# A change to a kernel

A Trainium2 kernel in raw Bass. Each change is traced through the code before it is run; then its result is given, and at the end why.

## The inputs

From the reference program:

~~~python
D_MODEL = 1024
BATCH = 1
SEQ = 512
DEPTH = 2
HEAD_DIM = 64
FOURIER_WIDTH = D_MODEL // 4
FOURIER_CH = HEAD_DIM
N_FOURIER_GROUPS = FOURIER_WIDTH // FOURIER_CH
ATTN_WIDTH = D_MODEL // 2
N_Q_HEADS = ATTN_WIDTH // HEAD_DIM
N_KV_HEADS = 2
KV_WIDTH = N_KV_HEADS * HEAD_DIM
MEM_WIDTH = D_MODEL // 4
N_MEM_HEADS = MEM_WIDTH // HEAD_DIM
N_MEM = 256
MIX_WIDTH = FOURIER_WIDTH + ATTN_WIDTH + MEM_WIDTH
IN_WIDTH = FOURIER_WIDTH + ATTN_WIDTH + 2 * KV_WIDTH + MEM_WIDTH
WINDOW = 128
BLOCK = 128
ROPE_THETA = 10000.0
D_FF = -(-8 * D_MODEL // (3 * 256)) * 256
EPS = 1e-6
NEG_INF = -1e30
D_FF_2 = 2816
NORM_EPS = 1e-6
LRU_WIDTH = 512
LRU_HEADS = 8
LRU_HEAD_DIM = LRU_WIDTH // LRU_HEADS
LRU_CONV_WIDTH = 4
LRU_C = 8.0
MLA_HEADS = 8
QK_NOPE_DIM = 64
QK_ROPE_DIM = 32
V_HEAD_DIM = 64
Q_LORA_RANK = 384
KV_LORA_RANK = 256
Q_BLOCK = 128
CONV_CH = 512
CONV_WIDTH = 31
N_BRANCH = 3
IN_A = 2 * LRU_WIDTH
IN_B = Q_LORA_RANK + KV_LORA_RANK + QK_ROPE_DIM
def setup_inputs(seed=0):
    out = dict(first_inputs(seed))
    for name, value in second_inputs(seed + 1).items():
        if name != "x":
            out[name + "_2"] = value
    return out
def setup_inputs(seed=0):
    import zlib
    import numpy as np
    out = dict(_drawn_inputs(seed))
    spreads = {}
    factors = {'sink': 8.0,
     'ffn1_norm_2': 8.0,
     'mix_norm_2': 4.463,
     'lru_conv_b_2': 2.886,
     'lru_b_gate_2': 25.369,
     'q_norm_2': 8.0,
     'kv_norm_2': 8.0,
     'conv_dw_b_2': 20.977,
     'conv_ln_g_2': 64.0,
     'conv_ln_b_2': 64.0,
     'conv_b_out_2': 47.665,
     'ffn2_norm_2': 8.0,
     'final_norm_2': 21.48,
     'b_in_2': 2.826}
    for name, (base, spread) in spreads.items():
        noise = np.random.default_rng([zlib.crc32(name.encode()), seed]).standard_normal(out[name].shape)
        drawn = base * np.exp(spread * noise) if base else spread * noise
        out[name] = __import__('jax').numpy.asarray(drawn.astype(out[name].dtype))
    for name, factor in factors.items():
        out[name] = (out[name] * factor).astype(out[name].dtype)
    return out
~~~

## The kernel

This version passes the check below. Parts that the changes do not touch are left out, as marked.

~~~python
from contextlib import ExitStack
import numpy as np
import concourse.bass as bass
from concourse import mybir
F32 = mybir.dt.float32
F32R = mybir.dt.float32r
I32 = mybir.dt.int32
ALU = mybir.AluOpType
ACT = mybir.ActivationFunctionType
P = 128
DEPTH = 2
SEQ = 512
# ... lines 13 to 18 left out
HEAD = 64
# ... lines 20 to 26 left out
MLA_HEADS = 8
QK = 96
PE_DIM = 32
# ... lines 30 to 32 left out
IN_C = IN_B + Q_RANK + KV_RANK + PE_DIM
# ... lines 34 to 43 left out
PARAM_ROWS = [
    ("g_pre_mix", 8), ("g_mem", 8), ("g_grp", 8), ("g_post_mix", 8), ("g_pre_ffn", 8),
    ("g_post_ffn", 8), ("ffn1_norm", 8), ("mix_norm", 8), ("b_a", 8), ("b_b", 5), ("b_kpe", 1),
# ... lines 47 to 52 left out
    at, columns = 0, {}
# ... lines 54 to 58 left out
    at = -(-at // P) * P
    columns["dw_w"] = (at, P)
    return columns, at // P + DEPTH
def rope_frequencies():
    half1 = HEAD // 2
    f1 = np.exp(np.float32(-np.log(10000.0)) * np.arange(half1, dtype=np.float32) * np.float32(2.0 / HEAD))
# ... lines 65 to 71 stand in the diff
    for r in range(n):
        base, j = r - r % (2 * half), r % (2 * half)
        if j < half:
            m[base + j + half, r] = -1.0
        else:
            m[base + j - half, r] = 1.0
    return m
CONSTS = {}
def constants():
    parts = []
    def add(name, a):
        wide = np.zeros((P, a.shape[1]), np.float32)
        wide[:a.shape[0]] = a
        CONSTS[name] = (sum(p.shape[1] for p in parts), a.shape[1])
        parts.append(wide)
    i = np.arange(P)
# ... lines 88 to 94 stand in the diff
    rot = rotate_half(P, HEAD // 2)
    add("rot_q", rot)
    for j in range(2):
        dup = np.zeros((P, P), np.float32)
        dup[HEAD * j + i % HEAD, i] = 1.0
        add(f"dup{j}", dup)
        add(f"rot_k{j}", dup @ rot)
    n = np.arange(HEAD)
    ang = 2 * np.pi * ((n[:, None] * n[None, :]) % HEAD) / HEAD
    for name, m in (("dft_cos", np.cos(ang) / 8.0), ("dft_sin", -np.sin(ang) / 8.0)):
        add(name, np.kron(np.eye(2), m).astype(np.float32))
    return np.ascontiguousarray(np.concatenate(parts, axis=1).astype(np.float32))
def sequence_dft():
    n = np.arange(SEQ // 2)
    k = np.concatenate([np.arange(0, SEQ, 2), np.arange(1, SEQ, 2)])
    ang = 2 * np.pi * ((n[:, None] * k[None, :]) % SEQ) / SEQ
    return np.ascontiguousarray(
        (np.stack([np.cos(ang), np.sin(ang)], axis=1) / np.sqrt(SEQ)).astype(np.float32))
class Tally:
    wrong = []
    carrier = None
    def __init__(self, eng_name):
        self.eng_name = eng_name
        self.n, self.turn, self.per_turn = {}, None, {}
        self.unit = self.split = self.group = 0
    def apart(self, eng):
        if self.turn is not None:
            eng.sem_inc(self.carrier, 1)
    def one(self, name, by=1):
        self.n[name] = self.n.get(name, 0) + by
        return by
    def now(self, name):
        value = self.n.get(name, 0)
        if self.turn is not None and self.per_turn.get(name, 0):
            value = self.turn * self.per_turn[name] + value
        return value
    def next(self, name, by=1):
        self.one(name, by)
        return self.now(name)
    def turns(self, eng, first, end, per_turn, label):
        start = dict(self.n)
        eng.sem_inc(self.carrier, 1)
        with eng.Fori(first, end) as turn:
            self.per_turn = per_turn
            self.turn = turn
# ... lines 140 to 142 left out
            yield turn
# ... lines 144 to 151 left out
            self.turn = None
# ... lines 153 to 175 left out
def two_blocks(nc, t, out):
# ... lines 177 to 185 left out
    KB = 1024
    ident = place("ident", [P, P])
    ones = place("ones", [P, P])
    rot_pe = place("rot_pe", [P, P])
# ... lines 190 to 204 left out
    cosT = place("cosT", [P, SEQ])
    sinT = place("sinT", [P, SEQ])
    X = place("X", [P, 4, SEQ])
# ... lines 208 to 224 left out
    REGION_B = top[0]
# ... lines 226 to 259 left out
        at = {"S1": 2 * slot, "S4": 2 * slot + 1, "A22": 4}[name]
# ... lines 261 to 265 left out
        at = ("S1", "S4").index(name)
# ... lines 267 to 285 left out
        at = b1[0]
        b1[0] += 4 * int(np.prod(shape[1:]))
        assert b1[0] <= top[0]
        return place(name, shape, dt, at=at)
# ... lines 290 to 317 left out
    REGION_T = b1[0]
# ... lines 319 to 326 left out
    craw = place("craw", [P, 6, SEQ], at=REGION_B + 32 * KB)
# ... lines 328 to 331 left out
    q_head = place("q_head", [P, MLA_HEADS, SEQ], at=REGION_T)
    kv_head = place("kv_head", [P, MLA_HEADS, SEQ], at=REGION_T + 16 * KB)
    v_head = place("v_head", [P, TC, MLA_HEADS * HEAD], at=REGION_T + 32 * KB)
# ... lines 335 to 339 left out
    def window_quads(q, k, v):
        quads = []
        for kv in range(2):
            for b in range(TC):
                first, end = max(b - 1, 0), min(b + 2, TC)
                rows = []
                for r in range(4):
                    half, chunk = (r // 2) * HEAD, 2 * kv + r % 2
                    rows.append((q[half:half + HEAD, chunk, b * P:(b + 1) * P],
                                 k[half:half + HEAD, kv, first * P:end * P]))
                vs = [[v[:, j, kv * HEAD:(kv + 1) * HEAD]] * 2 for j in range(first, end)]
# ... lines 351 to 354 left out
    def memory_quads(q, k, v):
        quads = []
        for pair in range(MEM_HEADS // 2):
            for c in range(2):
                rows = []
                for r in range(4):
                    half, b = (r // 2) * HEAD, 2 * c + r % 2
                    rows.append((q[half:half + HEAD, pair, b * P:(b + 1) * P], k[half:half + HEAD, pair, :]))
                vs = [[v[:, j, h * HEAD:(h + 1) * HEAD] for h in (2 * pair, 2 * pair + 1)] for j in range(MEM // P)]
# ... lines 364 to 369 left out
    with stack:
        G = [stack.enter_context(nc.psum_tensor(f"products{i}", [P, 2, SEQ], F32)) for i in range(2)]
        B4, B5, B6, B7 = (stack.enter_context(nc.psum_tensor(f"small{i}", [P, SEQ], F32)) for i in range(4))
        sems = {}
        def sem(name):
            sems[name] = stack.enter_context(nc.semaphore(name))
            return sems[name]
# ... lines 377 to 409 left out
        mem_loaded, c1_loaded, wf_zeroed, wf_loaded, dft_loaded = (
            sem(n) for n in ("mem_loaded", "c1_loaded", "wf_zeroed", "wf_loaded", "dft_loaded"))
# ... lines 412 to 417 stand in the diff
        t_ready, pt_ready, o_ready, o_used = (sem(n) for n in ("t_ready", "pt_ready", "o_ready", "o_used"))
        fill_done, fill_read = sem("fill_done"), sem("fill_read")
        gate_zeroed, gate_loaded = sem("gate_zeroed"), sem("gate_loaded")
        branch_ready = sem("branch_ready")
        bias_done, xa_ready = sem("bias_done"), sem("xa_ready")
# ... lines 423 to 436 left out
        def col(name, l, c, last=P):
            first, step = columns[name]
            return params[0:last, l * step + first + c:l * step + first + c + 1]
        row_order = (3, 2, 1, 0)
        score_banks = [B4[:], B5[:], B6[:], B7[:]]
        fill_bank, out_bank = G[0][:, 0, :], G[0][:, 1, :]
        first_columns = G[1][:, 0, 0:n_first]
# ... lines 444 to 458 left out
        def turn_bank(n):
            return G[1][:, n % 2, :]
# ... lines 461 to 465 left out
        def mla_turn_bank(h, last=False):
            return (B4, B5)[h % 2][:] if last or h >= last_heads else turn_bank(h)
        mla_out = [G[0][:, 0, :], G[0][:, 1, :]]
# ... lines 469 to 477 left out
        def token_banks(p):
            return ([G[p][:, 0, :], G[p][:, 1, :], G[1 - p][:, 0, :], G[1 - p][:, 1, :]], [B4[:], B5[:], B6[:], B7[:]])
# ... lines 480 to 482 left out
        def z_bank(pair):
            return G[pair][:, 0, 0:HALF]
        def y_bank(pair):
            return G[pair][:, 1, 0:HALF]
        def w_bank(pair):
            return (B4, B5)[pair][:, 0:HALF]
# ... lines 489 to 501 left out
        def _(sp):
# ... lines 503 to 523 left out
            def head_unit(w, l, first, heads, width, nk):
# ... lines 525 to 529 left out
                for part in (slice(0, HEAD), slice(HEAD, width)):
                    n = heads * (part.stop - part.start)
                    for k in range(nk):
                        sp.dma_start(raw[:, s, at + k * n:at + (k + 1) * n].rearrange("p (h e) -> p h e", h=heads),
                                     src[:, k, first:first + heads, part]).then_inc(raw_loaded[s], 16)
# ... lines 535 to 604 left out
        def _(pe):
# ... lines 606 to 661 left out
            def by_tokens(hi, lo, halves, before, last_stage=False):
# ... lines 663 to 690 left out
                def turn(i, t):
# ... lines 692 to 812 left out
            def latent_attention(first_heads, other_heads, later_queries):
# ... lines 814 to 820 left out
                def turn(h, blocks, last=False):
# ... lines 822 to 828 left out
                def product(pair, blocks):
# ... lines 830 to 947 left out
            for l in range(DEPTH):
# ... lines 949 to 961 left out
                beside = sums_beside()
# ... lines 963 to 970 left out
                def keys(j):
                    for bank, name in ((B4, f"dup{j}"), (B5, f"rot_k{j}")):
                        if j:
                            pe.wait_ge(rot_used, c.next("rot_used"))
                        pe.matmul(bank[:], c1[name][:], zkv[:, 0, :], start=True, stop=True).then_inc(rot_ready, 1)
# ... lines 976 to 998 left out
                def rotated_queries(first):
                    pe.wait_ge(read_out[spare], c.next(f"read_out{spare}"))
                    for i in range(2):
                        pe.matmul(G[spare][:, i, :], c1["rot_q"][:], qT[:, first + i, :],
                                  start=True, stop=True).then_inc(rot_ready, 1)
# ... lines 1004 to 1009 left out
                pe.wait_ge(rot_used, c.next("rot_used", 2))
# ... lines 1011 to 1076 left out
                def score(i):
# ... lines 1078 to 1080 left out
                    if i == 0:
                        pe.wait_ge(rope_ready, c.next("rope_ready", 4))
                    if i == TC:
                        pe.wait_ge(rope_ready, c.next("rope_ready", 2))
# ... lines 1085 to 1090 left out
                for i in range(len(quads) + 1):
                    if i <= ahead_from:
                        score(i)
                    if i:
                        qd = quads[i - 1]
                        blocks = qd["n"] // P
                        def turn(j):
# ... lines 1098 to 1101 left out
                        def product(j):
# ... lines 1103 to 1130 left out
                def before(u, n, t, k):
                    if (u, n, t) == (0, 2, 0):
                        spread_groups(mix_totals[1:2], (B5[:],))
# ... lines 1134 to 1143 left out
            for l in range(DEPTH):
# ... lines 1145 to 1155 left out
                def recurrence_gates(i):
# ... lines 1157 to 1159 left out
                    for j in range(2):
                        pe.matmul((B4, B5, B6, B7)[i % 2 * 2 + j][:], gate_w[:, i, j, :], xa[:, i, :],
# ... lines 1162 to 1170 left out
                wide_n = P + PE_DIM
                piece([(P, [(k * wide_n, a_hi[:, k, :], a_lo[:, k, :]) for k in range(DC)])])
                piece([(QK, [(k * wide_n + HEAD, a_hi[:, k, :], a_lo[:, k, :]) for k in range(DC)])])
# ... lines 1174 to 1178 left out
                piece(full_two_parts, tell=max(sum(RANKS, ())),
                      hooks={(0, 2): rank_sums, (1, 5): lambda: spread_groups(totals, (B4[:], B5[:]))})
                pe.wait_ge(al_ready, c.next("al_ready", 2))
                def heads_piece(blocks, copied=False):
# ... lines 1183 to 1186 left out
                    for b, terms in enumerate(blocks):
                        for k, (still, moving) in enumerate(terms):
                            for q, (i, j) in enumerate(((0, 0), (0, 1), (1, 0))):
                                mm = pe.matmul(G[pair][:, b, :], still[i], moving[j],
# ... lines 1191 to 1195 left out
                def head_columns(k, width, heads, part):
# ... lines 1197 to 1200 left out
                    return [w[:, s, at + heads.start * size:at + heads.stop * size] for w in (w_hi, w_lo)]
                take_unit()
                keys, values = slice(0, HEAD), slice(HEAD, P)
                for g in range(2):
                    heads_piece([[(both(3 + k, slice((2 * g + b) * P, (2 * g + b + 1) * P)),
                                   head_columns(k, P, slice(0, MLA_HEADS), values)) for k in range(2)] for b in range(2)])
# ... lines 1207 to 1238 stand in the diff
                pe.wait_ge(branch_ready, c.next("branch_ready", LC))
                def eight(at):
                    return (P, [(at + k * P, a_hi[:, k, :], a_lo[:, k, :]) for k in range(DC)])
                def four(at, width, hi, lo):
                    return (P, [(at + k * width, hi[:, k, :], lo[:, k, :]) for k in range(LC)])
                for j in range(DC // 2):
                    for b in range(2):
# ... lines 1246 to 1249 left out
                        if (j, b) == (DC // 2 - 1, 0):
                            pe.wait_ge(conv_done, c.next("conv_done"))
                            for i in range(LC):
                                mm = pe.matmul(B4[:], ones[:], conv[:, i, :], start=i == 0, stop=i == LC - 1)
                            mm.then_inc(mean_ready, 1)
                    take_unit()
                    for b in range(2):
                        piece([four(b * P, 2 * P, ya_hi, ya_lo), four(UNIT // 2 + b * P, 2 * P, yb_hi, yb_lo)])
                        if (j, b) == (DC // 2 - 1, 0):
                            sum_groups([conv_squares[0]], columns=B5[:])
# ... lines 1260 to 1284 left out
        def _(act):
# ... lines 1286 to 1318 left out
            def highs_of_x(gain, l, fresh=True):
                for i in range(DC):
# ... lines 1321 to 1323 left out
                    act.activation(a_hi[:, i, :], xT[:, i, :], ACT.Copy, scale=col(gain, l, i)).then_inc(ah_ready, 1)
            def operand_and_squares(gain, l):
                split_hi()
                for i in range(DC):
                    act.wait_ge(x_ready, c.next("x_ready"))
                    c.apart(act)
                    act.activation(a_hi[:, i, :], xT[:, i, :], ACT.Copy, scale=col(gain, l, i)).then_inc(ah_ready, 1)
# ... lines 1331 to 1338 left out
            def high_and_square(chunks, gain):
                group_read()
                c.apart(act)
                for i in chunks if gain else ():
                    c.apart(act)
                    act.activation(a_hi[:, i, :], xT[:, i, :], ACT.Copy, scale=col(*gain, i)).then_inc(ah_ready, 1)
# ... lines 1345 to 1349 left out
            def seven():
# ... lines 1351 to 1382 left out
                for i in range(N_PLAIN):
# ... lines 1384 to 1403 left out
                    else:
# ... lines 1405 to 1409 left out
                        act.activation(X[:, 2:4, :], G[p][:], ACT.Copy).then_inc(read_out[p], c.one(f"read_out{p}"))
# ... lines 1411 to 1533 left out
            def latent_attention(leave, left):
                def exponentials(i, rows):
                    for r in rows if i < MLA_HEADS else ():
                        if r == row_order[0]:
                            act.wait_ge(m_ready, c.next("m_ready"))
                        tile, at = prob_of[i][:, mla_row(r)], 4 * i + r
                        e = act.activation(tile, tile, ACT.Exp, bias=stats[:, 3, at:at + 1], scale=QK ** -0.5,
                                           accum_out=stats[:, 1, at:at + 1])
                        if r == row_order[-1]:
                            e.then_inc(e_ready, 1)
                def turned(half, n, last=False):
                    act.wait_ge(t_ready, c.next("t_ready"))
                    act.activation(mla_turned[half][:, 0:n], mla_turn_bank(2 * pair + half, last)[:, 0:n],
                                   ACT.Copy).then_inc(pt_ready, 1)
                exponentials(0, row_order)
                exponentials(1, row_order)
                for pair in range(MLA_HEADS // 2):
                    b, a = 2 * pair + 2, 2 * pair + 3
                    if 2 * pair == last_heads:
                        split_hi()
                    if pair == 0:
                        turned(0, SEQ)
                        turned(1, SEQ)
                        exponentials(b, row_order)
                    else:
                        exponentials(b, (3,))
                        turned(0, SEQ)
                        exponentials(b, (2,))
                        turned(1, SEQ)
                        exponentials(b, (1, 0))
                    turned(0, SEQ - P)
                    turned(1, SEQ - P)
                    if pair == 0:
                        left(LEFT_CHUNKS[:3])
                    else:
                        leave()
                    before_last = 2 * pair + 2 == last_heads
                    exponentials(a, (3,) if before_last else (3, 2))
                    turned(0, SEQ - P, before_last)
                    turned(1, SEQ - P, before_last)
                    exponentials(a, (2, 1, 0) if before_last else (1, 0))
                    if pair == 0:
                        left(LEFT_CHUNKS[3:])
                leave()
# ... lines 1578 to 1591 left out
            for i in range(FIRST_CHUNKS):
                act.wait_ge(turned, i + 1)
                act.activation(xT[:, i, :], (B4, B5, B6, B7)[i][:], ACT.Copy).then_inc(xt_first, 1)
# ... lines 1595 to 1597 left out
            for i in range(DC):
# ... lines 1599 to 1604 left out
                act.activation(a_hi[:, i, :], xT[:, i, :], ACT.Copy, scale=col("g_pre_mix", 0, i)).then_inc(ah_ready, 1)
            c.one("x_ready", DC)
            for l in range(DEPTH):
                if l == 0:
# ... lines 1609 to 1612 left out
                    act.activation(params[:, P:n_param_tiles * P], B4[:, 0:(n_param_tiles - 1) * P], ACT.Copy).then_inc(turn_copied, 1)
# ... lines 1614 to 1625 left out
                for i in range(DC):
                    act.activation(m_hi[:, i, :], memT[:, i, :], ACT.Copy, scale=col("g_mem", l, i)).then_inc(ah_ready, 1)
# ... lines 1628 to 1710 left out
            for l in range(DEPTH):
                ffn("ffn1_norm", l, False, between=(positions, lambda: sine(sinT, 3), lambda: sine(cosT, 0), softplus), next_gain=("mix_norm", l), early=l > 0)
                def conv_gate(j):
                    group_read()
                    c.apart(act)
                    act.activation(X[:, 3, :], X[:, 3, :], ACT.Sigmoid, bias=col("b_c", l, LC + j)).then_inc(bias_done, 1)
# ... lines 1717 to 1719 left out
                for j in range(4):
# ... lines 1721 to 1723 left out
                    for b in range(2):
                        i = 2 * j + b
                        dst = lru_in[:, i, :] if j < 2 else gelu[:, i - LC, :]
                        act.activation(dst, X[:, 2 + b, :], ACT.Identity if j < 2 else ACT.Gelu_apprx_tanh,
                                       bias=col("b_a", l, i)).then_inc(bias_done, 1)
                for i in range(LC):
                    for j, name in enumerate(("b_r", "b_i")):
                        act.wait_ge(gates_ready, c.next("gates_ready"))
                        c.apart(act)
                        act.activation(sig[:, i, j, :], (B4, B5, B6, B7)[i % 2 * 2 + j][:], ACT.Sigmoid,
                                       bias=col(name, l, i)).then_inc(sig_ready, 1)
# ... lines 1735 to 1757 left out
                for j in range(4):
# ... lines 1759 to 1765 left out
                    if j < 2:
                        for b in range(2):
                            act.activation(craw[:, 2 * j + b, :], X[:, 2 + b, :], ACT.Identity,
                                           bias=col("b_b", l, 2 * j + b)).then_inc(bias_done, 1)
                    elif j == 2:
# ... lines 1771 to 1777 stand in the diff
                    if j == 1:
                        for i in range(LC):
                            high_of_lru(i)
                        act.wait_ge(branch_ready, c.next("branch_ready", LC))
                    if j in (1, 2):
                        act.wait_ge(bias_done, c.now("bias_done"))
                        c.apart(act)
                        for i in (0, 1, 2, 3) if j == 1 else (4,):
                            act.activation(rank_squares[i], craw[:, i, :], ACT.Square).then_inc(sq_ready, 1)
                act.wait_ge(chunks_read, c.next("chunks_read"))
                for i in sum(RANKS, ()):
                    act.wait_ge(src_ready, c.next("src_ready"))
                    act.activation(a_hi[:, i, :], craw[:, i, :], ACT.Copy).then_inc(ah_ready, 1)
                act.wait_ge(piece_done, c.next("piece_done"))
                split_hi(6)
                def even_heads(tile, first):
# ... lines 1794 to 1796 left out
                    act.activation(tile[0:HEAD, first:first + 4:2, :], G[p][0:HEAD, :, :], ACT.Copy).then_inc(even_read, 1)
                def whole_piece(dst, blocks, done=None):
# ... lines 1799 to 1801 left out
                    copied = act.activation(dst, G[p][:, 0:blocks, :], ACT.Copy)
# ... lines 1803 to 1809 left out
                c.one("bias_done")
# ... lines 1811 to 1815 left out
                for u in range(2):
                    whole_piece(X[:, u:u + 1, :], 1, pe_copied)
                    even_heads(q_head, 4 * u)
# ... lines 1819 to 1821 left out
                def leave():
# ... lines 1823 to 1825 left out
                def left(chunks):
                    for chunk in chunks:
                        act.activation(a_hi[:, chunk, :], xT[:, chunk, :], ACT.Copy,
                                       scale=col("mix_norm", l, chunk)).then_inc(ah_ready, 1)
                latent_attention(leave, left)
                other_group()
                def gate(x, bias):
                    group_read()
                    c.apart(act)
                    for b in range(2):
                        g = act.activation(X[:, x + b, :], X[:, x + b, :], ACT.Sigmoid, bias=col("b_g", l, bias[b]))
# ... lines 1837 to 1854 left out
                for j in range(0, DC // 2, 2):
                    for half in range(2):
                        unit_done()
                        gate(2 * half, (2 * (j + half) + 2 * DC, 2 * (j + half) + 1 + 2 * DC))
                        if j == 0 and half == 0:
                            for i in range(LC):
                                act.wait_ge(ln_ready, c.next("ln_ready"))
                                c.apart(act)
                                act.activation(conv[:, i, :], conv[:, i, :], ACT.Silu, bias=col("ln_b", l, i),
                                               scale=col("ln_g", l, i)).then_inc(act_step, c.one("act_step"))
# ... lines 1865 to 1877 left out
        def _(dve):
            c = Tally("vector")
            def settled():
                dve.wait_ge(dve_step, c.now("dve_step"))
            def stepped(ins):
                ins.then_inc(dve_step, c.one("dve_step"))
# ... lines 1884 to 2016 left out
                def add(i, half):
                    dst = out_tok[:, i, half * SEQ:(half + 1) * SEQ]
                    dve.scalar_tensor_tensor(dst, (first, second)[half][i], scale, dst, ALU.mult, ALU.add).then_inc(
                        x_added, c.one("x_added"))
# ... lines 2021 to 2240 left out
            def ffn(gain, l, post, scale, between=None, early=False, next_gain=None, squares=True, last=False):
# ... lines 2242 to 2254 left out
                for i in range(2):
                    for j in range(2):
# ... lines 2257 to 2265 left out
                        p = group()
                        x2 = xT[:, bass.ds(i * 4 + 2 * j, 2), :]
                        taken(dve.scalar_tensor_tensor(x2, G[p][:], scale, x2, ALU.mult, ALU.add), p)
# ... lines 2269 to 2275 stand in the diff
                        n = (r + 1) * P
                        dve.wait_ge(s_ready, c.next("s_ready"))
                        c.apart(dve)
# ... lines 2279 to 2282 left out
                        if r == row_order[-1]:
                            dve.wait_ge(row_read, c.now("row_read"))
                            dve.tensor_scalar(stats[:, 3, four], stats[:, 0, four], -QK ** -0.5, None,
                                              ALU.mult).then_inc(m_ready, 1)
                def scale(h):
                    if h < MLA_HEADS:
# ... lines 2289 to 2294 left out
                            tile = prob_of[h][:, mla_row(r)]
                            scaled_row = dve.tensor_scalar(tile, tile, stats[:, 2, 4 * h + r:4 * h + r + 1], None, ALU.mult)
# ... lines 2297 to 2308 stand in the diff
                        dve.wait_ge(t_ready, c.next("t_ready", 6))
                    if 2 * pair == last_heads:
                        split_lo()
                    maxima(a, (3,))
                    gap(pair)
                    maxima(a, (2,))
                    scale(2 * pair + 2)
                    maxima(a, (1, 0))
# ... lines 2317 to 2323 stand in the diff
                    scale(a)
                leave(pair)
# ... lines 2326 to 2334 left out
            def rope_turns(tile=X):
                two_pi = 2 * np.pi
                c1_, rest = 6.28125, two_pi - 6.28125
                c2_ = float(np.round(rest * 2 ** 19) / 2 ** 19)
                c3_ = float(np.round((rest - c2_) * 2 ** 30) / 2 ** 30)
                c4_ = float(rest - c2_ - c3_)
# ... lines 2341 to 2355 left out
            def rope_angle_of_cosine(tile=X):
# ... lines 2357 to 2359 left out
                dve.tensor_scalar(tile[:, 0, :], tile[:, 2, :], float(np.pi / 2), None, ALU.add).then_inc(angle, c.one("angle"))
# ... lines 2361 to 2406 left out
            for i in range(FIRST_CHUNKS, DC):
                dve.wait_ge(turned, i + 2)
                dve.tensor_copy(xT[:, i, :], (B4, B5, B6, B7)[i % 4][:]).then_inc(xt_copied, 1)
# ... lines 2410 to 2412 left out
            for l in range(DEPTH):
# ... lines 2414 to 2440 left out
                def keys(j):
                    dve.wait_ge(rope_ready, c.now("rope_ready"))
                    dve.wait_ge(rot_ready, c.next("rot_ready", 2))
                    dve.tensor_tensor(kT[:, j, :], B4[:], cosT[:], ALU.mult).then_inc(rot_used, c.one("rot_used"))
                    dve.tensor_tensor(X[:, 2, :], B5[:], sinT[:], ALU.mult).then_inc(rot_used, c.one("rot_used"))
                    dve.wait_ge(rot_used, c.now("rot_used"))
                    dve.tensor_tensor(kT[:, j, :], kT[:, j, :], X[:, 2, :], ALU.add).then_inc(rope_ready, c.one("rope_ready"))
                def queries(banks, first, done, between=None):
                    dve.wait_ge(rope_ready, c.now("rope_ready"))
                    dve.wait_ge(rot_ready, c.next("rot_ready", 2))
# ... lines 2451 to 2460 left out
                    for i in range(2):
                        if i and between:
                            between()
                        dve.tensor_tensor(qT[:, first + i, :], qT[:, first + i, :], X[:, 2 + i, :],
                                          ALU.add).then_inc(rope_ready, c.one("rope_ready"))
# ... lines 2466 to 2610 left out
            for l in range(DEPTH):
# ... lines 2612 to 2668 left out
                def conv_gated(j):
                    dve.wait_ge(bias_done, c.next("bias_done"))
                    stepped(dve.scalar_tensor_tensor(glu[:, j, :], X[:, 2, :], col("b_c", l, j), X[:, 3, :],
# ... lines 2672 to 2678 left out
                for j in range(4):
# ... lines 2680 to 2683 left out
                    dve.wait_ge(bias_done, c.next("bias_done", 2))
# ... lines 2685 to 2696 left out
                for j in range(4):
# ... lines 2698 to 2703 left out
                    else:
                        taken(dve.tensor_tensor(X[0:QK, 2, :], G[p][0:QK, 0, :], rs[0:QK, :], ALU.mult), p)
# ... lines 2706 to 2711 left out
                    dve.wait_ge(bias_done, c.next("bias_done", 2 if j < 2 else 1))
# ... lines 2713 to 2722 left out
                for bank, chunks, (gain, less) in zip((B4, B5), RANKS, (("kv_norm", 3), ("q_norm", 0))):
                    dve.wait_ge(sum_ready, c.next("sum_ready"))
                    for i in chunks:
                        dve.scalar_tensor_tensor(craw[:, i, :], craw[:, i, :], col(gain, l, i - less), bank[:],
# ... lines 2727 to 2733 left out
                    for i in chunks:
                        low_of(a_lo[:, i, :], craw[:, i, :], a_hi[:, i, :], "al_ready")
# ... lines 2736 to 2739 left out
                def odd_heads(tile, first):
                    piece()
                    p = group()
                    taken(dve.tensor_copy(tile[0:HEAD, first + 1:first + 4:2, :], G[p][HEAD:P, :, :]), p)
                for _ in range(2):
                    piece()
                    c.one(f"read_out{group()}")
# ... lines 2747 to 2773 stand in the diff
                    dve.wait_ge(pe_copied, c.next("pe_copied"))
                    taken(dve.memset(tiny[:, 1, :], 0.0), p)
                    odd_heads(q_head, 4 * u)
# ... lines 2777 to 2793 stand in the diff
                    if i == 1:
                        lows_of_x(4, "mix_norm", l)
                    low_of(yb_lo[:, i, :], mla_out[i % 2], yb_hi[:, i, :], "o_used")
                    if i == 0:
                        lows_of_x(2, "mix_norm", l)
                    if i == 1:
                        conv_taps(2)
# ... lines 2801 to 2812 stand in the diff
                    dve.wait_ge(mean_ready, c.next("mean_ready"))
                    dve.wait_ge(conv_done, c.now("conv_done"))
                    c.apart(dve)
                    for i in range(LC):
                        less = dve.scalar_tensor_tensor(conv[:, i, :], B4[:], -1.0 / LRU, conv[:, i, :], ALU.mult, ALU.add)
                    less.then_inc(centred, c.one("centred"))
                for j in range(DC // 2):
# ... lines 2820 to 2828 left out
                    for b in range(2):
# ... lines 2830 to 2834 left out
                        taken(dve.tensor_tensor(gates, gates, G[p][:], ALU.mult), p)
# ... lines 2836 to 2841 left out
                        if (j, b) == (DC // 2 - 1, 0):
                            group_roots(*every, columns=B5[:])
                    settled()
                for j in range(0, DC // 2, 2):
# ... lines 2846 to 2858 left out
                    for half in range(2):
# ... lines 2860 to 2864 left out
                        for b in range(2):
                            done = dve.scalar_tensor_tensor(gates[:, b, :], G[p][:, b, :], col("conv_b_out", l, two.start + b),
# ... lines 2867 to 2878 left out
                for j in range(4):
# ... lines 2880 to 2882 left out
                    taken(dve.tensor_tensor(x2, x2, G[p][:], ALU.add), p)
# ... lines 2884 to 2889 left out
        def _(pool):
# ... lines 2891 to 2909 left out
            for name, tile in (("rot_pe", rot_pe), ("causal", causal)):
# ... lines 2911 to 2916 left out
            for l in range(DEPTH):
# ... lines 2918 to 2927 left out
                for half in range(2):
                    pool.dma_start(wf[half * HEAD:(half + 1) * HEAD, :, half * HEAD:(half + 1) * HEAD],
# ... lines 2930 to 2942 left out
            for l in range(DEPTH):
# ... lines 2944 to 2950 left out
                for half in range(2):
                    for i in range(2):
                        pool.dma_start(
                            gate_w[half * HEAD:(half + 1) * HEAD, :, i, half * HEAD:(half + 1) * HEAD],
                            t["lru_w_gate_2"][bass.ds(l, 1), half::2, :, i * HEAD:(i + 1) * HEAD].rearrange("o j c e -> c (o j) e"),
# ... lines 2956 to 2964 stand in the diff
    if Tally.wrong:
        raise ValueError(sorted({w[:3] for w in Tally.wrong}))
def row_copies(t, rows, columns):
# ... lines 2968 to 2975 left out
    for name, n in counts.items():
# ... lines 2977 to 2988 left out
        for l in range(DEPTH):
# ... lines 2990 to 2993 left out
            elif name == "b_kpe":
                dst = dst[:, 0:QK]
                src = t["b_in_2"][l:l + 1, IN_C - QK:IN_C]
            elif name in ("b_r", "b_i"):
                half = HEAD * (name == "b_i")
                dst = dst.rearrange("c (t e) -> c t e", t=2)
                src = t["lru_b_gate_2"][l, :, half:half + HEAD].rearrange("(c t) e -> c t e", t=2)
# ... lines 3001 to 3011 left out
def kernel(**inputs):
# ... lines 3013 to 3016 left out
    for name in _INS:
        arrays[f"in_{name}"] = np.ascontiguousarray(inputs[name])
# ... lines 3019 to 3026 left out
~~~

## The check

Each version is built for the chip and then run in the instruction-level simulator with its race detector on. The run must end, and the outputs must be finite and agree with the reference within bounds. A version can fail by a data race, a semaphore race, a deadlock, NaN or inf, wrong values, a read of memory that it has not written, or a refusal by the build. The simulator fills memory that was never written with NaN and refuses most reads of bytes that still belong to an earlier tile. The race detector takes semaphore waits and drains, with what follows from them, as order. Queue order serves between TensorE's matmuls and transposes, except in the row-tile case below; on another engine it does not order a compute instruction's write after an earlier compute instruction's read, whatever the distance. It also counts as data races, when nothing orders them, two engines on one PSUM bank and 32-partition quadrant, reads included; two matmuls from different row tiles of one tiling mode into one bank and quadrant; and two Pool instructions in which different Q7 cores both read or both write the same 16 partitions, the cores being counted from each operand's start partition. A wait on an engine's compute instruction covers its earlier compute instructions. Most reads of SBUF or PSUM bytes last written under another tensor's name are refused, padding included.

## Change 1, to the kernel above

~~~diff
--- before.py
+++ after.py
@@ -65,7 +65,7 @@
     f2 = np.float32(10000.0) ** (-np.arange(0, PE_DIM, 2, dtype=np.float32) / np.float32(PE_DIM))
     out = np.zeros((P, 2), np.float32)
     out[:, 0] = np.tile(f1.astype(np.float32), P // half1)
-    out[:, 1] = np.tile(f2.astype(np.float32), 2 * P // PE_DIM)
+    out[:, 1] = np.tile(np.concatenate([-f2, f2]).astype(np.float32), P // PE_DIM)
     return out
 def rotate_half(n, half):
     m = np.zeros((n, n), np.float32)
@@ -88,7 +88,7 @@
     add("ident", np.eye(P, dtype=np.float32))
     causal = np.where(i[None, :] <= i[:, None], 0.0, MASKED)
     add("causal", np.concatenate([np.zeros((P, 3 * P)), causal], axis=1))
-    add("rot_pe", rotate_half(P, PE_DIM // 2))
+    add("rot_pe", np.abs(rotate_half(P, PE_DIM // 2)))
     add("freq", rope_frequencies())
     before = np.where(i[None, :] >= i[:, None], 0.0, MASKED)
     add("window", np.concatenate([before, np.zeros((P, P)), causal], axis=1))
@@ -412,6 +412,8 @@
         rot_ready, rot_used, rope_ready = sem("rot_ready"), sem("rot_used"), sem("rope_ready")
         swap_ready, swap_copied = sem("swap_ready"), sem("swap_copied")
         even_read, pe_copied = sem("even_read"), sem("pe_copied")
+        key_biased, key_swapped, q_pe_swapped = sem("key_biased"), sem("key_swapped"), sem("q_pe_swapped")
+        q_pe_turned, q_pe_landed = sem("q_pe_turned"), [sem(f"q_pe_landed{j}") for j in range(2)]
         four_ready, four_copied = sem("four_ready"), sem("four_copied")
         row_read, chunks_read = sem("row_read"), sem("chunks_read")
         s_ready, m_ready, e_ready, p_ready = (sem(n) for n in ("s_ready", "m_ready", "e_ready", "p_ready"))
@@ -1207,32 +1209,31 @@
                 for g in range(2):
                     heads_piece([[(head_columns(k, P, slice(4 * g + 2 * b, 4 * g + 2 * b + 2), keys), both(3 + k))
                                   for k in range(2)] for b in range(2)])
-                pe.matmul(B5[0:QK, :], rot_pe[0:QK, 0:QK], craw[0:QK, 5, :], start=True, stop=True).then_inc(rot_ready, 1)
                 pe.wait_ge(al_ready, c.next("al_ready", 3))
-                def rotated(u, beside):
-                    pe.wait_ge(pe_copied, c.next("pe_copied"))
-                    pe.matmul((B4[:], G[beside][:, 1, :])[u], rot_pe[:], X[:, u, :], start=True, stop=True).then_inc(rot_ready, 1)
+                def rotated():
+                    pe.wait_ge(pe_copied, c.next("pe_copied", 2) - 1)
+                    pe.matmul(B4[:], rot_pe[:], X[:, 0, :], start=True, stop=True).then_inc(rot_ready, 1)
                 for u in range(2):
                     take_unit()
                     if u == 0:
                         pe.wait_ge(even_read, c.next("even_read"))
-                    turned_in = c.group % 2
                     heads_piece([[(head_columns(k, QK, slice(0, 4), slice(HEAD, QK)), both(k)) for k in range(3)]],
                                 copied=u == 1)
                     pe.wait_ge(even_read, c.next("even_read"))
                     heads_piece([[(head_columns(k, QK, slice(2 * b, 2 * b + 2), keys), both(k)) for k in range(3)]
                                  for b in range(2)])
-                    rotated(u, turned_in)
+                    if u == 0:
+                        rotated()
                 def first_heads():
-                    pe.wait_ge(rot_used, c.next("rot_used", 2))
+                    pe.wait_ge(rot_used, c.next("rot_used"))
                     pe.wait_ge(rope_ready, c.next("rope_ready", MLA_HEADS // 2))
                     pe.wait_ge(keys_landed, c.next("keys_landed", 16))
                 def other_heads():
                     pe.wait_ge(even_read, c.next("even_read"))
                     all_read_out()
-                    pe.wait_ge(rot_used, c.next("rot_used"))
                 def later_queries(heads):
-                    pe.wait_ge(rope_ready, c.next("rope_ready", heads))
+                    rest = int(heads > 1)
+                    pe.wait_ge(q_pe_landed[rest], c.next(f"q_pe_landed{rest}", 16 * heads))
                 last_pair = latent_attention(first_heads, other_heads, later_queries)
                 other_group()
                 pe.wait_ge(al_ready, c.next("al_ready", len(LEFT_CHUNKS)))
@@ -1771,7 +1772,9 @@
                         act.activation(craw[:, 4, :], X[:, 2, :], ACT.Identity, bias=col("b_b", l, 4)).then_inc(bias_done, 1)
                     else:
                         act.activation(craw[0:QK, 5, :], X[0:QK, 2, :], ACT.Identity,
-                                       bias=col("b_kpe", l, 0, QK)).then_inc(bias_done, 1)
+                                       bias=col("b_kpe", l, 0, QK)).then_inc(key_biased, 1)
+                        act.wait_ge(key_biased, c.next("key_biased"))
+                        act.sem_inc(bias_done, 1)
                     if j == 0:
                         c.one("bias_done", 2 + 8 + 1)
                     c.one("bias_done", 2 if j < 2 else 1)
@@ -2269,7 +2272,7 @@
                 for p in range(2):
                     dve.wait_ge(read_out[p], c.now(f"read_out{p}"))
                 low_and_square((DC - 2, DC - 1), next_gain)
-            def latent_attention(leave, beside, gap, first_other, rest_of_other, last_queries):
+            def latent_attention(leave, beside, gap, turned_second):
                 def maxima(i, rows):
                     four = slice(4 * i, 4 * i + 4)
                     for r in rows if i < MLA_HEADS else ():
@@ -2297,12 +2300,11 @@
                         scaled_row.then_inc(p_ready, c.one("p_ready"))
                 maxima(0, row_order)
                 maxima(1, row_order)
-                first_other()
+                turned_second()
                 scale(0)
                 maxima(2, (3,))
                 scale(1)
                 maxima(2, (2, 1, 0))
-                rest_of_other()
                 for pair in range(MLA_HEADS // 2):
                     a, b = 2 * pair + 3, 2 * pair + 4
                     if pair:
@@ -2317,7 +2319,8 @@
                     if pair:
                         leave(pair - 1)
                     else:
-                        last_queries()
+                        for rest in range(2):
+                            dve.wait_ge(q_pe_landed[rest], c.next(f"q_pe_landed{rest}", 16 * (1 + 2 * rest)))
                     maxima(b, (3,))
                     beside(pair)
                     maxima(b, (2, 1, 0))
@@ -2747,27 +2750,30 @@
                 odd_heads(kv_head, 0)
                 odd_heads(kv_head, 4)
                 turn = slice(HEAD, QK)
-                dve.wait_ge(rot_ready, c.next("rot_ready"))
-                dve.tensor_tensor(X[turn, 2, :], B5[turn, :], sinT[turn, :], ALU.mult).then_inc(rot_used, c.one("rot_used"))
+                dve.wait_ge(key_swapped, c.next("key_swapped", 32))
+                stepped(dve.tensor_tensor(X[turn, 2, :], craw[QK:P, 5, :], sinT[QK:P, :], ALU.mult))
                 stepped(dve.tensor_tensor(craw[turn, 5, :], craw[turn, 5, :], cosT[turn, :], ALU.mult))
                 settled()
-                dve.wait_ge(rot_used, c.now("rot_used"))
                 dve.tensor_tensor(craw[turn, 5, :], craw[turn, 5, :], X[turn, 2, :], ALU.add).then_inc(
                     keys_turned, c.one("keys_turned"))
                 split_lo(6)
                 dve.wait_ge(keys_turned, c.now("keys_turned"))
-                def turned_products(u, product):
+                def turned_first():
                     dve.wait_ge(rot_ready, c.next("rot_ready"))
-                    dve.tensor_tensor(X[:, 2 - 2 * u, :], product, sinT[:], ALU.mult).then_inc(rot_used, c.one("rot_used"))
-                def turned_plain(u):
-                    stepped(dve.tensor_tensor(X[:, u, :], X[:, u, :], cosT[:], ALU.mult))
+                    dve.tensor_tensor(X[:, 2, :], B4[:], sinT[:], ALU.mult).then_inc(rot_used, c.one("rot_used"))
+                    stepped(dve.tensor_tensor(X[:, 0, :], X[:, 0, :], cosT[:], ALU.mult))
                     settled()
                     dve.wait_ge(rot_used, c.now("rot_used"))
-                def turned_queries(u, heads):
-                    for j in heads:
+                    for j in range(4):
                         rows_j = slice(j * PE_DIM, (j + 1) * PE_DIM)
-                        dve.tensor_tensor(q_head[turn, 4 * u + j, :], X[rows_j, u, :], X[rows_j, 2 - 2 * u, :],
+                        dve.tensor_tensor(q_head[turn, j, :], X[rows_j, 0, :], X[rows_j, 2, :],
                                           ALU.add).then_inc(rope_ready, c.one("rope_ready"))
+                def turned_second():
+                    dve.wait_ge(q_pe_swapped, c.next("q_pe_swapped", 16 * 8))
+                    stepped(dve.tensor_tensor(X[:, 3, :], X[:, 3, :], sinT[:], ALU.mult))
+                    stepped(dve.tensor_tensor(X[:, 1, :], X[:, 1, :], cosT[:], ALU.mult))
+                    settled()
+                    dve.tensor_tensor(X[:, 1, :], X[:, 1, :], X[:, 3, :], ALU.add).then_inc(q_pe_turned, 1)
                 def queries_out(u):
                     piece()
                     p = group()
@@ -2777,17 +2783,10 @@
                     return p
                 conv_taps(2)
                 queries_out(0)
-                turned_products(0, B4[:])
-                turned_plain(0)
-                turned_queries(0, range(4))
+                turned_first()
                 split_lo()
-                beside_turned = queries_out(1)
-                def first_other():
-                    dve.wait_ge(rope_ready, c.now("rope_ready"))
-                    turned_products(1, G[beside_turned][:, 1, :])
-                def rest_of_other():
-                    turned_plain(1)
-                    turned_queries(1, range(1))
+                queries_out(1)
+                dve.wait_ge(rope_ready, c.now("rope_ready"))
                 def leave(i):
                     if i == 0:
                         dve.wait_ge(ah_ready, c.now("ah_ready") + 4)
@@ -2801,12 +2800,9 @@
                 def gap(pair):
                     for chunk in {1: (0, 1), 2: (3,)}.get(pair, ()):
                         lows_of_x(chunk, "mix_norm", l)
-                def last_queries():
-                    turned_queries(1, range(1, 4))
-                    dve.wait_ge(rope_ready, c.now("rope_ready"))
                 def beside(pair):
                     conv_taps(MLA_TAPS[pair])
-                latent_attention(leave, beside, gap, first_other, rest_of_other, last_queries)
+                latent_attention(leave, beside, gap, turned_second)
                 other_group()
                 every = ((tuple(range(LC)),), conv_squares)
                 def centre():
@@ -2956,9 +2952,20 @@
                         ).then_inc(gate_loaded, 16)
                 c.one("piece_done", 80 - 16)
                 inverse_roots(TC, 2 * TC)
+                half = PE_DIM // 2
+                pool.wait_ge(key_biased, c.next("key_biased"))
+                for at in (0, half):
+                    pool.dma_start(craw[QK + at:QK + at + half, 5, :], craw[QK - half - at:QK - at, 5, :]).then_inc(key_swapped, 16)
                 pool.wait_ge(keys_turned, c.next("keys_turned"))
                 pool.dma_start(kv_head[HEAD:QK, :, :],
                                craw[HEAD:QK, 5, :].unsqueeze(1).broadcast_to([PE_DIM, MLA_HEADS, SEQ])).then_inc(keys_landed, 16)
+                pool.wait_ge(pe_copied, c.next("pe_copied", 2))
+                for at in range(0, P, half):
+                    other = at ^ half
+                    pool.dma_start(X[at:at + half, 3, :], X[other:other + half, 1, :]).then_inc(q_pe_swapped, 16)
+                pool.wait_ge(q_pe_turned, c.next("q_pe_turned"))
+                for j in range(4):
+                    pool.dma_start(q_head[HEAD:QK, 4 + j, :], X[j * PE_DIM:(j + 1) * PE_DIM, 1, :]).then_inc(q_pe_landed[min(j, 1)], 16)
                 inverse_roots(TC, TC)
                 token_sums()
             token_roots()
~~~

### Trace

1. The hunks in order.
   - `rope_frequencies`: column 1 becomes `tile([-f2, f2], 4)`.
   - `constants`: `rot_pe` becomes its absolute value.
   - Semaphores: `key_biased`, `key_swapped`, `q_pe_swapped`, `q_pe_turned` and `q_pe_landed[0..1]` are new.
   - PE: the key matmul into B5 and the second query rotation into `G[beside][:, 1, :]` go; the waits on `rot_used`, `pe_copied` and `rope_ready` change.
   - ACT: the key bias signals `key_biased`, then a `sem_inc` of `bias_done`.
   - DVE attention: the callbacks shrink to `turned_second`, and a wait on `q_pe_landed` enters pair 0.
   - DVE rotation: keys read `craw[96:128, 5]`; the first queries keep B4; the second use `X[:, 3]` and `X[:, 1]`.
   - DVE call site: `first_other`, `rest_of_other` and `last_queries` go.
   - Pool: 2 key swaps, 8 query swaps and 4 landing DMAs.

2. Shapes and signs. f2 has 16 values, so the concatenation has 32, and 128 // 32 = 4 copies fill 128 rows. In `rotate_half`, `m[base + j + half, r] = -1.0` for j < 16 gave -x[j+16]. It now gives +x[j+16], and the sine row carries frequency -f2, so its product is -x[j+16]·sin. For j >= 16 both signs stay plus. The cosine is sin(angle + π/2), and cos(-a) = cos(a). The identity holds.

3. Does range reduction accept negative angles? The constants `c1_`, `c2_`, `c3_`, `c4_` show a split of 2π, but the rounding lines of `rope_turns` are left out. Nothing printed makes it one-sided; the point remains unseen.

4. Key swap by hand. For at = 0, `craw[96:112, 5]` takes `craw[80:96, 5]`. For at = 16, `craw[112:128, 5]` takes `craw[64:80, 5]`. Row 96+j therefore holds x[(j+16) mod 32]. DVE multiplies it by `sinT[QK:P, :]`; rows 96..127 repeat the 32-row pattern of rows 64..95, so the signs match. Both inputs start at partition 96, one quadrant, so the Trainium skill's hang condition for a DVE instruction with two SBUF inputs in different quadrants does not arise. The output lies in X rows 64..95, as `turn` says.

5. Who orders that swap? ACT writes `craw[0:QK, 5, :]` with `.then_inc(key_biased, 1)`. Pool waits for 1 in layer 0 and 2 in layer 1. Each swap adds 16; DVE waits `c.next("key_swapped", 32)`, 32 then 64, the full count of both. `craw[turn, 5]` is overwritten only after that wait, so both DMA reads have ended. Rows 96..127 are written by DMA under `craw` before DVE reads them, so nothing unwritten is read.

6. Could `bias_done` rise before its data? `act.wait_ge(key_biased, c.next("key_biased"))` stands before `act.sem_inc(bias_done, 1)`. That closes the danger of a sequencer instruction running ahead of the activation. The increment count remains one, as `c.one("bias_done", 2 if j < 2 else 1)` records.

7. Key products: the sine and cosine products are both `stepped`, and `settled()` waits for both before the add. The removed wait on `rot_used` is thus replaced. The add signals `keys_turned`, and Pool waits for that before the broadcast into `kv_head`.

8. Rotation counts. Per layer PE now signals `rot_ready` once, from `rotated()` at u = 0, and `turned_first` takes one. `rot_used` rises once there, and `first_heads` waits `c.next("rot_used")`, one. `rope_ready` rises four times for j = 0..3, and PE waits `MLA_HEADS // 2` = 4. All three counts balance in both layers.

9. `pe.wait_ge(pe_copied, c.next("pe_copied", 2) - 1)` waits 1 in layer 0 and 3 in layer 1. ACT's first `whole_piece` reaches those values; the second reaches 2 and 4, which PE need not await for rotation. Does `heads_piece(..., copied=u == 1)` consult the PE tally of `pe_copied`? Its head is left out. A current-value wait there would now ask for the copy that its own piece feeds; no printed line shows such a wait. The point remains unseen.

10. Bank use. B4 is read by `turned_first`, which signals `rot_used` before PE starts scores. The old wait in `other_heads` protected `G[beside][:, 1, :]`; with that matmul gone, its bank has no reader, and `all_read_out()` still covers the ordinary copies. B5 loses its only reader here, so no conflict is added.

11. First queries: DVE writes `X[:, 2]` after the key add was awaited by `keys_turned`. `X[:, 0]` is scaled after `rot_ready`, so PE's read of it is over. Both products are awaited by `settled()` and `rot_used`; the four adds use the same `rows_j` on both inputs and so the same quadrant.

12. Query swaps: at = 0 gives `X[0:16, 3] <- X[16:32, 1]`; at = 64 gives rows 64..79 from 80..95; at = 112 gives rows 112..127 from 96..111. `at ^ half` stays inside a 32-row head. Pool first waits `c.next("pe_copied", 2)`, 2 then 4, so ACT's write of `X[:, 1]` has ended. Earlier ACT reads of `X[:, 2 + b]` precede that activation on ACT, and the wait covers them. Earlier DVE accesses to `X[:, 3]` come before the add that signals `keys_turned`, and Pool has waited for that.

13. `turned_second` waits 16 * 8 = 128, then 256: eight full completions. The in-place products touch `X[:, 3]` and `X[:, 1]`; `settled()` precedes their sum, and the sum signals `q_pe_turned`. The plain product cannot overtake the swap's read because the full swap count came first. Whether an omitted line of `conv_taps` uses `X[:, 3]` is not visible; the printed lines give it no other user in this interval.

14. Landing: j = 0 adds 16 to `q_pe_landed[0]`; j = 1, 2, 3 add 48 to `q_pe_landed[1]`. DVE asks `16 * (1 + 2 * rest)`, thus 16 and 48. PE asks `16 * heads` with `rest = int(heads > 1)`. The former adds ran over `range(1)` and `range(1, 4)`, giving call sizes 1 and 3 against the old `rope_ready` total of 8. Those match. The source `X[32j:32j+32, 1]` is one head, and the destination `q_head[64:96, 4+j]` has 32 rows. DMA may take these partition ranges since partitions lie in dim 0.

15. Can the DMAs race old or later data? Pool inherits DVE's earlier waits through `q_pe_turned`, at the point where DVE previously wrote these `q_head` bytes. PE awaits landing before the second heads. DVE's pair-0 wait covers reuse of `X[:, 1]`. A Pool wait only for issue would not suffice; these waits use full completion counts, as the Trainium skill requires.

16. Is there a cycle? DVE does `maxima(0)`, `maxima(1)`, then waits for swaps. Those swaps need ACT's second copy, not a later head. Pool then waits for `turned_second`, which needs only the swaps. Landing precedes the pair-0 wait and does not depend on it. Pool's `inverse_roots(TC, TC)` moves later, but nothing printed makes this path depend on it.

17. The riskiest new access is the landing into `q_head[HEAD:QK, 4 + j, :]`; `pe.wait_ge(q_pe_landed[rest], ...)` closes its read, and `q_pe_turned` closes its source. No printed line shows a fault; the remaining doubt lies in the omitted angle reduction, `heads_piece` and scratch use. The forecast is a pass.

Verdict before the run: it passes the check (chance of passing: 75 in 100).

### Result

The version passed the check. It also gave the right result on a Trainium2 chip.

## Why change 1 passed

A near version failed with a semaphore race:

~~~text
SemaphoreRace: PE (I-11385) waits for semaphore $186 q_pe_landed >= 16, which can be met by Pool (I-33926) (incremented it to 16) and also by Pool (I-33929) (incremented it to 64): on hardware the wait may pass after either.
~~~

From that version to this one:

~~~diff
--- before.py
+++ after.py
@@ -414,5 +414,5 @@
         even_read, pe_copied = sem("even_read"), sem("pe_copied")
         key_biased, key_swapped, q_pe_swapped = sem("key_biased"), sem("key_swapped"), sem("q_pe_swapped")
-        q_pe_turned, q_pe_landed = sem("q_pe_turned"), sem("q_pe_landed")
+        q_pe_turned, q_pe_landed = sem("q_pe_turned"), [sem(f"q_pe_landed{j}") for j in range(2)]
         four_ready, four_copied = sem("four_ready"), sem("four_copied")
         row_read, chunks_read = sem("row_read"), sem("chunks_read")
@@ -1233,5 +1233,6 @@
                     all_read_out()
                 def later_queries(heads):
-                    pe.wait_ge(q_pe_landed, c.next("q_pe_landed", 16 * heads))
+                    rest = int(heads > 1)
+                    pe.wait_ge(q_pe_landed[rest], c.next(f"q_pe_landed{rest}", 16 * heads))
                 last_pair = latent_attention(first_heads, other_heads, later_queries)
                 other_group()
@@ -2318,4 +2319,7 @@
                     if pair:
                         leave(pair - 1)
+                    else:
+                        for rest in range(2):
+                            dve.wait_ge(q_pe_landed[rest], c.next(f"q_pe_landed{rest}", 16 * (1 + 2 * rest)))
                     maxima(b, (3,))
                     beside(pair)
@@ -2962,5 +2966,5 @@
                 pool.wait_ge(q_pe_turned, c.next("q_pe_turned"))
                 for j in range(4):
-                    pool.dma_start(q_head[HEAD:QK, 4 + j, :], X[j * PE_DIM:(j + 1) * PE_DIM, 1, :]).then_inc(q_pe_landed, 16)
+                    pool.dma_start(q_head[HEAD:QK, 4 + j, :], X[j * PE_DIM:(j + 1) * PE_DIM, 1, :]).then_inc(q_pe_landed[min(j, 1)], 16)
                 inverse_roots(TC, TC)
                 token_sums()
~~~

The riskiest point is the split arrival of the second four query heads. PE first needs only head 4, then three more.

The near version put all four Pool DMAs on one `q_pe_landed`, and PE's first wait asked 16 of 64. Its message says that wait "can be met by Pool (I-33926)" and also by I-33929, which "incremented it to 64". The rule is in the Trainium skill's page on DMA: two DMAs in flight on one semaphore let a partial count be filled by the other's engine completions, so 16 does not prove head 4 landed. The message shows the checker applies it.

In the passing version `.then_inc(q_pe_landed[min(j, 1)], 16)` sends j = 0 alone to semaphore 0 and j = 1, 2, 3 to semaphore 1. PE waits `16 * heads` on `q_pe_landed[rest]`: 16 of 16, then 48 of 48; in the next layer 32 and 96. Each wait asks the full total issued so far, so no subset meets it.

The DVE loop over `rest` also waits 16 and 48 before going on, which orders any later DVE write to the source `X[:, 1]` after the DMA reads. The message does not concern that wait; the change without it is not run.

`q_pe_swapped` and `key_swapped` are shared too, but waited only at their full 128 and 32.

The trace in hindsight. The forecast was right. Step 14 decided it: it recounted 16 and 48 correctly. It did not ask why two semaphores exist, so the real risk was closed by numbers without its rule; step 15 came nearest with "full completion counts".

Step 10 is false in "its bank has no reader": `even_heads` and `odd_heads` still read both halves of `G[p]`; only the rotation's reader went.

Step 15 is false in "at the point where DVE previously wrote these `q_head` bytes": those adds ran in `rest_of_other()` after `maxima(2, (2, 1, 0))` and in `last_queries()` in pair 0, while `turned_second()` runs before `scale(0)`.

Steps 3, 9 and 13 left doubts on omitted lines: the angle reduction, `heads_piece` and `conv_taps`. The pass settles them for this test, and the chip run agrees.

To carry over. When compute writes are replaced by several DMAs awaited in parts, check that every wait on a semaphore asks the full count of all DMAs that may be in flight on it, save those ordered after the wait or after the completions it counts, or that each part has its own semaphore.
